# A change to a kernel

A Trainium2 kernel in raw Bass. Each change is traced through the code before it is run; then its result is given, and at the end why.

## The inputs

From the reference program:

~~~python
D_MODEL = 1024
BATCH = 1
SEQ = 512
DEPTH = 1
HEAD_DIM = D_MODEL // 16
RET_HEADS = 8
NSA_HEADS = 8
NSA_KV_GROUPS = 2
HEADS_PER_GROUP = NSA_HEADS // NSA_KV_GROUPS
RET_WIDTH = RET_HEADS * HEAD_DIM
NSA_WIDTH = NSA_HEADS * HEAD_DIM
MIX_WIDTH = RET_WIDTH + NSA_WIDTH
KV_WIDTH = NSA_KV_GROUPS * HEAD_DIM
RET_CHUNK = 128
RET_ROPE_BASE = 10000.0
NSA_ROPE_BASE = 500000.0
ROPE_DIM = HEAD_DIM // 4
CMP_BLOCK = 32
CMP_STRIDE = 16
CMP_HIDDEN = 256
SLC_BLOCK = 64
SLC_TOPK = 16
WINDOW = 512
NSA_QBLK = 64
NEG = -1e30
BIG = 1e9
EPS = 1e-6
SPLITS = (RET_WIDTH, RET_WIDTH, RET_WIDTH, RET_WIDTH, NSA_WIDTH, 6 * KV_WIDTH, 3 * NSA_HEADS, NSA_WIDTH)
PROJ_WIDTH = sum(SPLITS)
MEM_LEN = 256
CONV_CH = 512
CONV_GROUPS = 8
CONV_WIDTH = 3
MOBA_HEADS = 8
MOBA_HEAD_DIM = 64
MOBA_WIDTH = MOBA_HEADS * MOBA_HEAD_DIM
MOBA_BLOCK = 256
MOBA_TOPK = 3
MOBA_QCHUNK = 16
MEM_HEADS = 4
MEM_HEAD_DIM = 128
MEM_WIDTH = MEM_HEADS * MEM_HEAD_DIM
N_BRANCH = 3
IN_COLS = sum(IN_SPLITS)
def setup_inputs(seed=0):
    out = dict(first_inputs(seed))
    for name, value in second_inputs(seed + 1).items():
        if name != "x":
            out[name + "_2"] = value
    return out
def setup_inputs(seed=0):
    import zlib
    import numpy as np
    out = dict(_drawn_inputs(seed))
    spreads = {}
    factors = {'g_post': 2.691,
     'cmp_pe_k': 8.0,
     'cmp_pe_v': 6.545,
     'g_mix_2': 3.185,
     'b_gate_2': 8.0,
     'conv_b_2': 26.444,
     'moba_q_gain_2': 32.975,
     'moba_k_gain_2': 32.206,
     'g_mem_2': 8.0,
     'memq_gain_2': 8.0,
     'memk_gain_2': 8.0,
     'g_ffn_2': 16.209,
     'ffn_conv_b_2': 22.848}
    for name, (base, spread) in spreads.items():
        noise = np.random.default_rng([zlib.crc32(name.encode()), seed]).standard_normal(out[name].shape)
        drawn = base * np.exp(spread * noise) if base else spread * noise
        out[name] = __import__('jax').numpy.asarray(drawn.astype(out[name].dtype))
    for name, factor in factors.items():
        out[name] = (out[name] * factor).astype(out[name].dtype)
    return out
~~~

## The kernel

This version passes the check below. Parts that the changes do not touch are left out, as marked.

~~~python
from contextlib import ExitStack
import numpy as np
import concourse.bass as bass
from concourse import mybir
ALU = mybir.AluOpType
ACT = mybir.ActivationFunctionType
F32 = mybir.dt.float32
F32R = mybir.dt.float32r
BF16 = mybir.dt.bfloat16
I32 = mybir.dt.int32
AX_X = mybir.AxisListType.X
P = 128
S = 512
D = 1024
NT = S // P
H = 8
DH = 64
MEM = 256
MH, MDH = 4, 128
KT = D // P
NCMP = 31
DFF = 2816
EPS = 1e-6
NEG = -1e30
TWO_PI_A = 6.28125
TWO_PI_B = float(np.float32(np.float16(2 * np.pi - TWO_PI_A)))
TWO_PI_C = float(2 * np.pi - TWO_PI_A - TWO_PI_B)
ROUND = 12582912.0
NF_RET, NF_NSA = 32, 8
NF = NF_RET + NF_NSA
C_INV, C_VSC, C_XI, C_TRI = 0, NF, NF + 8, NF + 16
C_ID = C_TRI + P
C_DEC = C_ID + P
C_CMPB = C_DEC + 4
C_ROW = C_CMPB + NT * 32
CST = C_ROW + NT
N_CONST, N_PARAM = 5, 2
COLS = (("b_ada", 24), ("g_pre", 8), ("g_post", 8), ("b_gate", 24), ("conv_w", 12), ("conv_b", 4), ("gq", 1),
        ("gk", 1), ("gmq", 1), ("gmk", 1), ("ffw", 88), ("cpe", 32), ("ca", 8), ("cb", 8), ("cg", 8), ("eps", 1),
        ("epsg", 1))
N_COLS = sum(n for _, n in COLS[:12])
def columns(a):
    tile = lambda v: v.reshape(-1, P).T
    pair = lambda v: np.tile(v, 2)[:, None]
    parts = [tile(a["b_ada"][0]), tile(a["g_pre"][0]), tile(a["g_post"][0]), tile(a["b_gate_2"]),
             tile(a["conv_w_2"].reshape(-1)), tile(a["conv_b_2"]), pair(a["moba_q_gain_2"]),
             pair(a["moba_k_gain_2"]), a["memq_gain_2"][:, None], a["memk_gain_2"][:, None],
             tile(a["ffn_conv_w_2"].reshape(-1)), tile(a["ffn_conv_b_2"]), tile(a["cmp_pe_k"].reshape(-1)),
             tile(a["cmp_pe_v"].reshape(-1))]
    return np.ascontiguousarray(np.concatenate(parts, axis=1))
def constants():
    c = np.zeros((P, CST), np.float32)
    f = np.float32
    c[:, C_INV:C_INV + NF_RET] = np.power(f(10000.0), -np.arange(NF_RET, dtype=f) / f(NF_RET))
    c[:, C_INV + NF_RET:C_INV + NF] = np.power(f(500000.0), -np.arange(NF_NSA, dtype=f) / f(NF_NSA))
    log_g = np.log1p(-np.power(2.0, -5.0 - np.arange(H)))
    p = np.arange(P)
    c[:, C_VSC:C_VSC + H] = np.exp(-(p[:, None] + 1.0) * log_g)
    even_odd = [0, 2, 4, 6, 1, 3, 5, 7]
    c[:, C_XI:C_XI + H] = np.exp((p[:, None] + 1.0) * log_g[even_odd])
    c[:, C_TRI:C_TRI + P] = p[:, None] <= p[None, :]
    for h in range(H):
        c[(h % 2) * DH:(h % 2) * DH + DH, C_DEC + h // 2] = np.exp(P * log_g[h])
    c[:, C_ID:C_ID + P] = np.eye(P, dtype=f)
    for t in range(NT):
        for n in range(32):
            ok = (n < NCMP) & (16 * n + 31 <= t * P + p)
            c[:, C_CMPB + t * 32 + n] = np.where(ok, 0.0, NEG)
        c[:, C_ROW + t] = (t * P + p >= 31)
    return c
PANELS1 = [
    ("N1", 2560, 512), ("N2", 3072, 280), ("NQ", 2048, 512), ("RQ", 0, 512), ("RK", 512, 512),
    ("RV", 1024, 512), ("NG", 3352, 512), ("RG", 1536, 512)]
PANELS2 = [("Q", "A", 1536), ("K", "A", 2048), ("V", "A", 2560), ("QM", "A", 3072),
           ("CC", "B", 512), ("CX", "B", 1024), ("CB", "B", 0)]
GATE0 = 3584
FFN_GROUPS = [4, 4, 4, 4, 4, 2]
class Plan:
    def __init__(self):
        self.beats, self.steps, self.units, self.src = [], [], [], []
    def panel(self, name, form, cols, srcs, tiles=4, base=0, n=512, **more):
        first = len(self.beats)
        for i, s in enumerate(srcs):
            self.units.append(s)
            for j in range(tiles):
                self.beats.append(dict(name=name, form=form, u=len(self.units) - 1, j=j, n=n,
                                       first=i == 0, last=i == len(srcs) - 1,
                                       kts=[(base[i] + q, q) for q in range(4)], steps=[], mid=[],
                                       unit_first=j == 0, bank=j, **more))
        return first
    def step(self, start, mid=False, **s):
        s["k"], s["place"] = len(self.steps), (start, bool(mid))
        self.steps.append(s)
        self.beats[start]["mid" if mid else "steps"].append(s["k"])
        return s["k"]
def segments(family):
    for a in range(0, H, 4):
        for e in range(2):
            for h in (a + e, a + e + 2):
                yield [(h, 3, 0)]
                yield [(h, 0, 0), (h, 2, P)]
            yield [(a + e, 1, 0), (a + e + 2, 1, 2 * P)]
def spread(pl, todo, b, mid, last, last_mid, also=()):
    places = []
    while (b, -mid) <= (last, -last_mid):
        places.append((b, mid))
        b, mid = (b, 0) if mid else (b + 1, 1)
    free = [p for p in places if not (p[1] == 0 and (p[0], 1) in also)]
    n = 0
    for place in places:
        if place in free:
            i = free.index(place)
            while n < len(todo) and n * len(free) // len(todo) <= i:
                pl.step(place[0], mid=bool(place[1]), **todo[n])
                n += 1
        if place in also:
            pl.step(place[0], mid=bool(place[1]), **also[place])
        if pl.steps[-1]["place"] != (place[0], bool(place[1])):
            pl.step(place[0], mid=bool(place[1]), kind="nop")
def make_plan():
    pl = Plan()
    step, beats = pl.step, pl.beats
    b0 = {}
    for name, c0, n in PANELS1:
        b0[name] = pl.panel(name, "A", c0, [("w_in", 512 * i, c0, n) for i in range(2)], base=[0, 4], n=n)
    def turns(name, to, nb, last=True):
        for j in range(NT):
            b = b0[name] + 4 + j
            step(b + 1, mid=True, kind="tr", to=to, j=j, nb=nb, beat=b)
            if j < NT - 1 or last:
                step(b + 1, kind="nop")
    def nop(b, mid=True):
        step(b, mid=mid, kind="nop")
    turns("N1", "n1", 4)
    nop(b0["N2"] + 1)
    turns("N2", "n2", 2, last=False)
    nop(b0["NQ"], 0)
    step(b0["NQ"] + 1, mid=True, kind="gp", c=0)
    step(b0["NQ"] + 1, kind="gp", c=1)
    nop(b0["NQ"] + 2)
    pl.cmv = step(b0["NQ"] + 2, kind="cmv")
    nop(b0["NQ"] + 3)
    step(b0["NQ"] + 4, mid=True, kind="hid")
    step(b0["NQ"] + 4, kind="kct")
    turns("NQ", "nq", 4, last=False)
    step(b0["RQ"], kind="gates")
    nop(b0["RQ"] + 1)
    todo = [dict(kind="cmp", j=t) for t in range(NT)]
    for br in range(2):
        todo += [dict(kind="sm", fam="nsa", br=br, segs=s) for s in segments("nsa")]
    also = {}
    for name in ("RQ", "RK"):
        for j in range(NT):
            b = b0[name] + 4 + j
            also[b + 1, 1] = dict(kind="tr", to=name.lower(), j=j, nb=4, beat=b)
    spread(pl, todo, b0["RQ"] + 1, 0, b0["NG"] + 2, 0, also)
    nop(b0["NG"] + 3)
    nop(b0["NG"] + 3, 0)
    ng, rg = b0["NG"] + 4, b0["RG"]
    for i in range(NT):
        step(ng + i, mid=True, kind="ret", j=i // 2, half=i % 2)
        step(ng + i, kind="trh", src="att", j=i, kt=12, beat=ng + i, flip=0)
    nth = NT
    for i, mid, kinds in ((0, 1, ("ret",)), (0, 0, (0,)), (1, 1, ("ret",)), (1, 0, ("ret", 1)), (2, 1, ("ret",)),
                          (2, 0, (2,)), (3, 1, ("nop", "nop")), (3, 0, (3,)), (4, 1, ("nop",))):
        for kind in kinds:
            if kind == "ret":
                step(rg + i, mid=bool(mid), kind="ret", j=nth // 2, half=nth % 2)
                nth += 1
            elif kind == "nop":
                nop(rg + i, mid)
            else:
                step(rg + i, mid=bool(mid), kind="gn", j=kind)
    wo = [pl.panel("WO", "A", c, [("w_out", 512 * i, 512 * c, 512) for i in (1, 0)], base=[12, 8], c=c)
          for c in range(2)]
    for j in range(NT):
        step(wo[0] + j, kind="trh", src="ret", j=j, kt=8, beat=b0["RG"] + 4 + j)
        nop(wo[0] + j + 1)
    nop(wo[0] + 4, 0)
    for j in range(2):
        step(wo[0] + 5 + j, mid=True, kind="mnorm", j=j)
        nop(wo[0] + 5 + j, 0)
    for i in range(2):
        for half in range(2):
            step(wo[0] + 8 + i, mid=half == 0, kind="trh", src="mem", j=i, half=half, kt=4 * half)
    nop(wo[0] + 10)
    nop(wo[0] + 10, 0)
    mk = pl.panel("MK", "A", 0, [("w_mem", 512 * i, 0, 512) for i in range(2)], tiles=2, base=[0, 4])
    mv = pl.panel("MV", "A", 1, [("w_mem", 512 * i, 512, 512) for i in range(2)], tiles=2, base=[0, 4])
    w4 = wo[1] + 4
    def j1(j):
        return dict(kind="j1", j=j, beat=w4 + j)
    def j2(j):
        return dict(kind="j2", j=j, which=0)
    def th(j, half):
        return dict(kind="trh", src="x", j=j, half=half, kt=8 + 4 * half)
    def qn(j):
        return dict(kind="qn", src="MK", j=j, nh=MH, beat=mk + 2 + j)
    def tr(j):
        return dict(kind="tr", to="mk", j=j, nb=4, beat=mk + 2 + j)
    idle = dict(kind="nop")
    at, mid = w4, False
    for s in (j1(0), idle, j1(1), j2(0), j1(2), j2(1), j1(3), th(0, 0), th(0, 1), j2(2), th(1, 0), th(1, 1), j2(3),
              th(2, 0), th(2, 1), th(3, 0), th(3, 1), qn(0), tr(0), qn(1), tr(1), idle, idle):
        step(at, mid=mid, **s)
        at, mid = (at, False) if mid else (at + 1, True)
    assert at <= mv + 4
    e0 = {}
    for name, form, c0 in PANELS2:
        e0[name] = pl.panel(name, form, c0, [("w_in_2", 512 * i, c0, 512) for i in range(2)], base=[8, 12])
    for name in ("Q", "K", "QM"):
        for j in range(NT):
            b = e0[name] + 4 + j
            step(b, kind="qn", src=name, j=j, nh=MH if name == "QM" else H, beat=b)
            step(b + 1, mid=True, kind="tr", to=name, j=j, nb=4, beat=b)
        nop(b + 1, 0)
        nop(b + 2)
    branches = [("conv", 0, 0), ("mem", 2, 4), ("moba", 1, 0)]
    g0 = {}
    for i, (name, gi, base) in enumerate(branches):
        for c in range(2):
            col = GATE0 + D * gi + 512 * c
            g0[name, c] = pl.panel("G", "B", col, [("w_in_2", 512 * q, col, 512) for q in range(2)],
                                   base=[8, 12], gi=gi, c=c)
            pl.panel("B", "B", c, [("w_br_" + name, 0, 512 * c, 512)], base=[base], i=i, c=c)
    todo = []
    for t in range(NT):
        todo += [dict(kind="sm", fam="mem", segs=[(2 * a, t, 0), (2 * a + 1, t, MEM)]) for a in range(2)]
        todo += [dict(kind="nop"), dict(kind="trh", src="ymem", j=t, kt=4)]
    todo += [dict(kind="sm", fam="moba", segs=s) for s in segments("moba")]
    todo += [dict(kind="nop")] * 3
    at = g0["conv", 0] + 6
    spread(pl, todo, e0["CC"] + 1, 0, at, 0)
    todo = [dict(kind="trh", src="ymoba", j=t, kt=0) for t in range(NT)] + [dict(kind="nop")] * 2
    assert at < g0["conv", 0] + 8
    at = g0["mem", 0]
    while todo:
        step(at, **todo.pop(0))
        at += 1
    w2 = [pl.panel("WY", "A", c, [("w_o", 512 * i, 512 * c, 512) for i in range(2)], base=[4, 8], c=c)
          for c in range(2)]
    w4 = w2[1] + 4
    def th2(j):
        return [dict(kind="trh", src="x2", j=j, half=half, kt=(12, 0)[half]) for half in range(2)]
    def n2(j):
        return [dict(kind="j2", j=j, which=1, beat=w4 + j)]
    for at, mid, todo in ((0, 0, n2(0)), (1, 0, n2(1)), (2, 0, th2(0)[:1] + n2(2)),
# ... lines 248 to 250 left out
    def up(g):
        act, ch, n = (4, 8)[g % 2], sum(FFN_GROUPS[:g]), FFN_GROUPS[g] * P
        if FFN_GROUPS[g] == 4:
            for name, c0 in (("UA", 0), ("UB", DFF)):
                pl.panel(name, "B", 0, [("w_up", 512 * i, c0 + ch * P, n) for i in range(2)], base=[12, 0], ch=ch,
                         act=act)
        else:
            f = pl.panel("UX", "B", 0, [("w_up2", 512 * i, ch * P, n) for i in range(2)], base=[12, 0], ch=ch,
                         act=act, packed=True)
            for b in beats[f:]:
                b["name"] = "UA" if b["j"] < 2 else "UB"
    def down(g):
        act, ch = (4, 8)[g % 2], sum(FFN_GROUPS[:g]) * P
        if FFN_GROUPS[g] == 4:
            for c in range(2):
                pl.panel("DN", "A", c, [("w_down", ch, 512 * c, 512)], base=[act], c=c, final=False)
        else:
            pl.units.append(("w_down2", ch, 0, 0))
            for c in range(2):
                for j in range(NT):
                    beats.append(dict(name="DN", form="A", u=len(pl.units) - 1, j=j, n=512, first=True, last=True,
                                      kts=[(act + q, 2 * q + c) for q in range(2)], steps=[], mid=[], bank=j,
                                      unit_first=c == 0 and j == 0, c=c, final=True))
    up(0)
    for g in range(1, len(FFN_GROUPS)):
# ... lines 276 to 281 left out
def has(s, phase):
    kind = s["kind"]
    return phase in {
        "nop": (), "tr": ("turn", "take"), "gp": ("turn", "take"), "trh": ("turn", "take"), "cmv": ("rows",),
        "hid": ("scores", "probs", "turn", "take"), "kct": ("turn", "take"), "gates": ("probs",),
        "cmp": ("scores", "rows", "probs", "turn", "take", "values", "out"),
        "sm": ("scores", "rows", "probs", "turn", "take", "values", "out"),
        "ret": ("scores", "rows", "turn", "take", "values", "out") if s.get("j") != 3 else
        ("scores", "rows", "values", "out"),
        "gn": ("rows", "probs", "norm"), "mnorm": ("probs", "norm"), "j1": ("probs", "norm"), "j2": ("probs", "norm"),
        "qn": ("rows", "probs", "norm"),
    }[kind]
def finish_plan(pl):
    pl.count = {}
# ... lines 296 to 300 left out
        pl.count[phase] = at
# ... lines 302 to 323 left out
    pl.unit_end = {}
# ... lines 325 to 339 left out
    pl.src_of_beat = {}
    pl.src_mem = {}
# ... lines 342 to 358 left out
def kib(arena, a, n):
    return arena[:, a * 256:(a + n) * 256]
def build(nc, t_in, out):
    pl = make_plan()
    beats, steps, units, count = pl.beats, pl.steps, pl.units, pl.count
    NU = len(units)
    with ExitStack() as ctx:
        def sb(name, shape, dt=F32):
            return ctx.enter_context(nc.sbuf_tensor(name, shape, dt))
        def ps(name):
            return ctx.enter_context(nc.psum_tensor(name, [P, 512], F32))
        def sem(name):
            return ctx.enter_context(nc.semaphore(name))
        raw = sb("raw", [P, 2, 2048])
        w_hi = sb("w_hi", [P, 2, 4, 512], F32R)
        w_lo = sb("w_lo", [P, 2, 4, 512], F32R)
# ... lines 375 to 381 left out
        rope_s = sb("rope_s", [P, 5, NF])
        gp = sb("gp", [P, D])
        cols = sb("cols", [P, sum(n for _, n in COLS)])
        w2s = sb("w2s", [P, 2, 2, DH])
# ... lines 386 to 390 left out
        def view(start, size, pat=None, **kw):
            v = kib(arena, start, size)
            return v.rearrange(pat, **kw) if pat else v
# ... lines 394 to 402 left out
        cblk = view(48, 8, "p (v g n) -> p v g n", v=2, g=2)
        cmv = view(56, 8, "p (v m g n) -> p v m g n", v=2, m=16, g=2)
        kvT = view(68, 4, "p (v n) -> p v n", v=2)
        rqT = view(16, 8, "p (b n) -> p b n", b=4)
# ... lines 407 to 441 left out
        x1_dram = nc.dram_tensor("x1_scratch", [S, D], F32).ap()
        CI = {}
# ... lines 444 to 487 left out
        out_saved = sem("out_saved")
        raw_in = [sem(f"raw_in{i}") for i in range(2)]
        hi_ready = sem("hi_ready")
        lo_ready = sem("lo_ready")
        beat_done = sem("beat_done")
        scores_ready = sem("scores_ready")
# ... lines 494 to 502 left out
        evac_dve = sem("evac_dve")
        ready_dve = sem("ready_dve")
        ready_act = sem("ready_act")
        ready_pe = sem("ready_pe")
        pair_act = sem("pair_act")
        chain_dve = sem("chain_dve")
        chain_act = sem("chain_act")
        pair_n = {}
        n = 0
        for b in beats:
            if b["last"] and b["name"] in ("NG", "RG", "UA"):
                n += 1
                pair_n[b["b"]] = n
        def wait_beat(eng, b):
            eng.wait_ge(beat_done, b + 1)
        def wait_evac(eng, b):
            if beats[b]["evac"] == "act":
                eng.wait_ge(evac_act, beats[b]["evac_n"])
            else:
                eng.wait_ge(evac_dve, beats[b]["evac_n"])
        def wait_taken(eng, k):
            if has(steps[k], "norm"):
                eng.wait_ge(normed, count["norm"][k])
            elif steps[k]["kind"] == "sm":
                eng.wait_ge(taken_act, count["take_act"][k])
            else:
                eng.wait_ge(taken_dve, count["take_dve"][k])
        def in_pt(s):
            return has(s, "turn") and (s["kind"] != "trh" or s["src"] in ("ymem", "ymoba"))
        def turn_bank(s):
            return pt if in_pt(s) else sc[score_bank(s)]
        def score_bank(s):
            return (s["k"] + s.get("flip", s["kind"] == "trh")) % 2
        def wait_probs_slot(eng, k):
            if k >= 2 and steps[k - 2]["kind"] in ("sm", "cmp", "hid"):
                eng.wait_ge(turned, count["turn"][k - 2])
        def wait_region(eng, kt, upto):
            for b in reversed(beats[:upto + 1]):
                if any(a == kt for a, _ in b["kts"]):
                    wait_beat(eng, b["b"])
                    return
        writers = {}
        for s in steps:
            if s["kind"] == "trh":
                for q in range(4):
                    writers.setdefault(s["kt"] + q, []).append((s["in_beat"], "step", s["k"], s["j"]))
        for b in beats:
            if b["last"]:
                if b["name"] == "CB":
                    b["act_kt"] = 0 + b["j"]
                elif b["name"] == "B" and b["i"] == 2:
                    b["act_kt"] = (4 if b["c"] == 0 else 8) + b["j"]
                elif b["name"] == "UB":
                    b["act_kt"] = b["act"] + b["j"] - (2 if b.get("packed") else 0)
                else:
                    continue
                writers.setdefault(b["act_kt"], []).append((b["b"], "beat", b["b"], b["j"]))
        waited = {}
        def wait_activations(pe, b):
            if b["b"] < 2 * NT:
                pe.wait_ge(h_taken, b["b"] + 1)
            for kind in ("step", "beat"):
                found = [w[2] for a, _ in b["kts"] for w in writers.get(a, []) if w[0] < b["b"] and w[1] == kind and
                         (kind == "beat" or b["form"] == "B" or w[3] == b["j"])]
                if found and max(found) > waited.get(kind, -1):
                    waited[kind] = max(found)
                    if kind == "step":
                        wait_taken(pe, max(found))
                    else:
                        wait_evac(pe, max(found))
        DVE_TAB, DVE_RMS, DVE_X = 1, 2, 3
        eps_ready = sem("eps_ready")
        h_taken = sem("h_taken")
        stage_ready = sem("stage_ready")
        stage_high = sem("stage_high")
        xbank = [*pj, *sc, pt, po]
        with nc.Block() as block:
            @block.sync
            def _(sp):
                n = 0
                which = consts_in
                def load(dst, s):
                    nonlocal n
                    n += 16
                    sp.dma_start(dst, s).then_inc(which, 16)
                load(cst[:], t_in["cst"])
                load(posi[:, 0:4], t_in["positions"].rearrange("a (t p) -> p (a t)", p=P))
                load(cols[:, 0:N_COLS], t_in["cols"])
                for g in range(2):
                    load(posi[32 * g:32 * g + NCMP, 4:5],
                         t_in["positions"][0, 31:512].rearrange("(n s) -> n s", s=1)[0:481:16])
                sp.dma_start(crow, t_in["c"].broadcast_to([P, D])).then_inc(crow_in, 16)
                sp.dma_start(x0, t_in["x"].rearrange("a (t p) d -> p (a t) d", p=P)).then_inc(x_in, 16)
                ada = t_in["ada_t"].rearrange("(c m p) k -> p c m k", m=2, p=P)
                def load_ada(i):
                    sp.dma_start(ada_t[:, ada_slot[i]], ada[:, ada_chunk[i]]).then_inc(ada_in[ada_slot[i]], 16)
                for i in range(8):
                    if i >= 4:
                        sp.wait_ge(ada_used, i - 3)
                    if i == 4:
                        sp.dma_start(raw[:, 0], t_in["weights"][0]).then_inc(raw_in[0], 16)
                    if i == 7:
                        sp.dma_start(raw[:, 1], t_in["weights"][1]).then_inc(raw_in[1], 16)
                    load_ada(i)
                for i in range(8, 12):
                    if i >= 10:
                        sp.wait_ge(ada_used, 8)
                    load_ada(i)
                assert n == 16 * N_CONST
                which = params_in
                for v, kv in enumerate("kv"):
                    load(w2s[:, v], t_in["cmp_w2_" + kv].rearrange("a (m p) n -> p (a m) n", p=P))
                assert n == 16 * (N_CONST + N_PARAM)
                wst = t_in["weights"]
                with sp.Fori(1, NU // 2) as i:
                    for s in range(2):
                        sp.wait_ge(lo_ready, i * 4 - 2 + 2 * s)
                        sp.dma_start(raw[:, s], wst[bass.ds(i * 2 + s, 1)].rearrange("a p n -> p (a n)")).then_inc(
                            raw_in[s], 16)
                if NU % 2:
                    sp.wait_ge(lo_ready, 2 * NU - 4)
                    sp.dma_start(raw[:, 0], wst[NU - 1]).then_inc(raw_in[0], 16)
                for j in range(NT):
                    b = [b for b in beats if b["name"] == "DN" and b["final"] and b["c"] == 1 and b["j"] == j][0]
                    wait_evac(sp, b["b"])
                    sp.dma_start(out.rearrange("a (t p) d -> p (a t) d", p=P)[:, j], x2[:, j]).then_inc(out_saved, 16)
                sp.wait_ge(out_saved, 16 * NT)
            @block.gpsimd
            def _(pool):
                def low(s, n):
                    for half in range(2):
                        pool.wait_ge(hi_ready, n + half - 1)
                        z = slice(2 * half, 2 * half + 2)
                        nc.gpsimd.tensor_tensor(w_lo[:, s, z].rearrange("p k n -> p (k n)"),
                                                raw[:, s, 1024 * half:1024 * half + 1024],
                                                w_hi[:, s, z].rearrange("p k n -> p (k n)").bitcast(F32),
                                                ALU.subtract).then_inc(lo_ready, 1)
                def h_low(n):
                    half, j = divmod(n, NT)
                    pool.wait_ge(stage_high, n + 1)
                    kt, q = slice(4 * half, 4 * half + 4), slice(P * j, P * j + P)
                    nc.gpsimd.tensor_tensor(a_lo[:, kt, q], stage[:, n % 4], a_hi[:, kt, q].bitcast(F32),
                                            ALU.subtract).then_inc(h_taken, 1)
                h_low(0)
                low(0, 2)
                for n in range(1, NT):
                    h_low(n)
                low(1, 4)
                for n in range(NT, 2 * NT):
                    h_low(n)
                with pool.Fori(1, NU // 2) as i:
                    for s in range(2):
                        low(s, i * 4 + 2 + 2 * s)
                if NU % 2:
                    low(0, 2 * NU)
            @block.tensor
            def _(pe):
                for n in range(2 * NT):
                    half, j = divmod(n, NT)
                    pe.wait_ge(ready_act, j + 3)
                    for q in range(4):
                        mm = pe.transpose(xbank[n][:, P * q:P * q + P],
                                          x0[:, j, 512 * half + P * q:512 * half + P * q + P], ident)
                    mm.then_inc(ready_pe, 1)
                def projection(b):
                    if b["unit_first"]:
                        pe.wait_ge(lo_ready, 2 * b["u"] + 1)
                    if b["first"]:
                        if b["bank_prev"] is not None:
                            if beats[b["bank_prev"]]["name"] in ("NG", "RG"):
                                pe.wait_ge(pair_act, pair_n[b["bank_prev"]])
                            else:
                                wait_evac(pe, b["bank_prev"])
                    wait_activations(pe, b)
                    s = b["u"] % 2
                    n = b["n"]
                    dst = pj[b["bank"]][:, 0:n] if b["form"] == "A" else pj[b["bank"]][:]
                    last = len(b["kts"]) - 1
                    for i, (a, q) in enumerate(b["kts"]):
                        if i == (last + 1) // 2:
                            for k in b["mid"]:
                                step(k)
                        if b["unit_first"] and q == 2:
                            pe.wait_ge(lo_ready, 2 * b["u"] + 2)
                        if b["form"] == "A":
                            st = (a_hi[:, a, P * b["j"]:P * b["j"] + P], a_lo[:, a, P * b["j"]:P * b["j"] + P])
                            mv = (w_hi[:, s, q, 0:n], w_lo[:, s, q, 0:n])
                        else:
                            st = (w_hi[:, s, q, P * b["j"]:P * b["j"] + P], w_lo[:, s, q, P * b["j"]:P * b["j"] + P])
                            mv = (a_hi[:, a], a_lo[:, a])
                        for z, (x, y) in enumerate(((0, 0), (0, 1), (1, 0))):
                            mm = pe.matmul(dst, st[x], mv[y], start=b["first"] and i == 0 and z == 0,
                                           stop=b["last"] and i == last and z == 2)
                    mm.then_inc(beat_done, 1)
                bank_user = {}
                def wait_score_bank(k):
                    n = score_bank(steps[k])
                    p = bank_user.get(n)
                    if p is not None:
                        if steps[p]["kind"] == "trh":
                            wait_taken(pe, p)
                        elif has(steps[p], "probs"):
                            pe.wait_ge(probs_ready, count["probs"][p])
                        else:
                            pe.wait_ge(rows_ready, count["rows"][p])
                    else:
                        pe.wait_ge(h_taken, 2 * NT)
                    bank_user[n] = k
                def heads(s, h):
                    if s["fam"] == "mem":
                        return (slice(0, P), qmT[:, h], kmT[:, h], vm[:, :, MDH * h:MDH * h + MDH])
                    p = slice(DH * (h % 2), DH * (h % 2) + DH)
                    if s["fam"] == "moba":
                        return p, qT[:, h // 2], kT[:, h // 2], vmo[:, :, DH * h:DH * h + DH]
                    g = h // 4
                    v = (vsel, vwin)[s["br"]]
                    return p, nqT[:, h // 2], ncT[:, 2 * s["br"] + g], v[:, :, DH * g:DH * g + DH]
                def ready_inputs(k):
                    s = steps[k]
                    to = {"nsa": "nq", "mem": "QM", "moba": "QM"}.get(s.get("fam")) or {"cmp": "nq", "ret": "rk"}[
                        s["kind"]]
                    wait_taken(pe, max(p for p in range(k) if steps[p].get("to") == to))
                    names = {"sm": {"nsa": "NQ", "moba": "V", "mem": "MV"}.get(s.get("fam")), "ret": "RV",
                             "cmp": "NQ"}.get(s["kind"])
                    bb = [b for b in beats if b["name"] == names and b["last"]][-1]
                    wait_evac(pe, bb["b"])
                def scores(k):
# ... lines 730 to 734 left out
                    if s["kind"] == "hid":
                        pe.wait_ge(rows_ready, count["rows"][pl.cmv])
                        pe.wait_ge(w1_in, 32)
                        for v in range(2):
                            for m in range(2):
                                o = (2 * v + m) * 64
                                for q in range(16):
                                    mm = pe.matmul(dst[:, o:o + 64], w1[:, v, q, P * m:P * m + P],
                                                   cmv[:, v, q].rearrange("p g n -> p (g n)"),
                                                   start=q == 0, stop=q == 15)
                    elif s["kind"] == "cmp":
                        ready_inputs(k)
                        for c in range(H // 2):
                            mm = pe.matmul(dst[:, 64 * c:64 * c + 64], nqT[:, c, P * s["j"]:P * s["j"] + P],
                                           kcT[:, c // 2].rearrange("p e n -> p (e n)"), start=True, stop=True)
                    elif s["kind"] == "ret":
                        ready_inputs(k)
                        p = slice(DH * s["half"], DH * s["half"] + DH)
                        q = slice(P * s["j"], P * s["j"] + P)
                        for c in range(4):
                            mm = pe.matmul(dst[:, P * c:P * c + P], rkT[p, c, q], rqT[p, c, q], start=True,
                                           stop=True)
                    else:
                        ready_inputs(k)
                        for h, t, o in s["segs"]:
                            p, q, kk, _ = heads(s, h)
                            n = MEM if s["fam"] == "mem" else P * (t + 1)
                            mm = pe.matmul(dst[:, o:o + n], q[p, P * t:P * t + P], kk[p, 0:n], start=True,
                                           stop=s["fam"] == "mem")
                            if s["fam"] != "mem":
                                mm = pe.matmul(dst[:, o + n - P:o + n], idb[:], maskb[:], start=False, stop=True)
                    mm.then_inc(scores_ready, 1)
                def turn(k):
# ... lines 768 to 773 left out
                    else:
                        for p in range(k - 1, -1, -1):
                            if in_pt(steps[p]):
                                wait_taken(pe, p)
                                break
                    if kind == "gp":
                        pe.wait_ge(ready_dve, DVE_X)
                        for q in range(4):
                            mm = pe.matmul(pt[:, P * q:P * q + P], gate[:, 4 * s["c"] + q], ident, start=True,
                                           stop=True)
                    elif kind == "tr":
                        for p in range(k - 1, k - 4, -1):
# ... lines 786 to 826 left out
                    elif kind == "ret":
                        e = DH * s["half"]
                        for c in range(4):
                            z = slice(P * c + e, P * c + e + DH)
                            mm = pe.matmul(pt[e:e + DH, DH * c:DH * c + DH], rk[:, s["j"], z], rv[:, s["j"], z],
                                           start=True, stop=True)
                    else:
                        pe.wait_ge(probs_ready, count["probs"][k])
# ... lines 835 to 841 left out
                def values(k):
# ... lines 843 to 851 left out
                    if s["kind"] == "ret":
# ... lines 853 to 857 left out
                        for c in range(4):
                            d = po[:, DH * c:DH * c + DH]
                            if s["j"]:
                                pe.matmul(d, rqT[e:e + DH, c, P * s["j"]:P * s["j"] + P],
                                          Rst[e:e + DH, s["j"] % 2, c], start=True, stop=False)
                            mm = pe.matmul(d, pret[:, s["nth"] % 4, P * c:P * c + P],
                                           rv[:, s["j"], P * c + e:P * c + e + DH], start=s["j"] == 0, stop=True)
                    elif s["kind"] == "cmp":
                        wait_taken(pe, k)
                        for g in range(2):
                            mm = pe.matmul(po[:, 256 * g:256 * g + 256], probT[:, k % 2, P * g:P * g + P],
                                           vbd[:, g].rearrange("p r n -> p (r n)"), start=True, stop=True)
                    else:
                        wait_taken(pe, k)
# ... lines 872 to 881 left out
                def step(k):
                    scores(k)
                    if k >= 3:
                        values(k - 3)
                    if k >= 2:
                        turn(k - 2)
# ... lines 888 to 892 left out
            def _(act):
                marks = {}
                def link(ins):
                    marks["c"] = marks.get("c", 0) + 1
                    ins.then_inc(chain_act, 1)
                    act.wait_ge(chain_act, marks["c"])
                def done(ins, s, key):
                    marks[key] = marks.get(key, 0) + 1
                    ins.then_inc(s, 1)
                    act.wait_ge(s, marks[key])
                A = nc.scalar.activation
                def high(u, half):
                    if half == 0:
                        act.wait_ge(raw_in[u % 2], 16 * (u // 2 + 1))
                        if u >= 2:
                            wait_beat(act, pl.unit_end[u - 2])
                    done(A(w_hi[:, u % 2, 2 * half:2 * half + 2].rearrange("p k n -> p (k n)"),
                           raw[:, u % 2, 1024 * half:1024 * half + 1024], ACT.Copy), hi_ready, "hi")
                act.wait_ge(crow_in, 16)
                done(A(crow, crow, ACT.Silu), ready_act, "r")
# ... lines 913 to 989 left out
                def take(k):
                    s = steps[k]
                    if s["kind"] not in ("sm", "trh"):
                        return
                    act.wait_ge(turned, count["turn"][k])
                    if s["kind"] == "trh":
                        wait_region(act, s["kt"], s["in_beat"] - s["mid"])
                        done(A(a_hi[:, s["kt"]:s["kt"] + 4, P * s["j"]:P * s["j"] + P],
                               turn_bank(s)[:].rearrange("p (b n) -> p b n", b=4), ACT.Copy), high_taken, "h")
                        return
                    done(A(probT[:, k % 2], pt[:], ACT.Copy), taken_act, "t")
                def step(k):
                    probs(k)
                    if k >= 2:
                        take(k - 2)
                        s = steps[k - 2]
                        if s["kind"] == "tr" and s["to"] == "n1" and s["j"] == NT - 1:
                            wait_taken(act, k - 2)
                            for l in range(2):
                                for g in range(2):
                                    act.dma_start(cblk[DH * l:DH * l + DH, :, g, 0:S - l],
                                                  kvT[DH * g:DH * g + DH, :, l:S]).then_inc(gather_in, 16)
                last_nsa = max(s["k"] for s in steps if s.get("fam") == "nsa")
                for b in beats:
                    if b["unit_first"] and b["u"] >= 1 and b["u"] + 1 < NU:
                        high(b["u"] + 1, 0)
                    for k in b["mid"]:
                        step(k)
                    if b["unit_first"] and b["u"] >= 1 and b["u"] + 1 < NU:
                        high(b["u"] + 1, 1)
                    name = b["name"]
                    if name == "N2" and b["last"] and b["j"] == 0:
                        act.wait_ge(ada_used, 11)
                        for v, kv in enumerate("kv"):
                            act.dma_start(w1[:, v], t_in["cmp_w1_" + kv].rearrange("a (m p) n -> p (a m) n", p=P)
                                          ).then_inc(w1_in, 16)
                    if b["last"]:
# ... lines 1027 to 1071 left out
                    if name == "RG" and b["last"] and b["j"] == 3:
                        last_ret = max(s["k"] for s in steps if s["kind"] == "ret")
                        act.wait_ge(out_taken, count["out"][last_ret])
                        act.dma_start(g_mem_row, t_in["g_mem_2"].rearrange("(a d) -> a d", a=1).broadcast_to([P, D])
                                      ).then_inc(gmem_in, 16)
                        act.dma_start(memr, t_in["mem_2"].rearrange("a (t p) d -> p (a t) d", p=P)).then_inc(mem_in, 16)
                    if name == "WO" and b["first"] and b["c"] == 0 and b["j"] == 0:
                        p = max(s["k"] for s in steps if s["kind"] == "trh" and s["src"] == "att")
                        wait_taken(act, p)
                        act.dma_start(g_row, t_in["g_mix_2"].rearrange("(a d) -> a d", a=1).broadcast_to([P, D])
                                      ).then_inc(grow_in, 16)
                    if name == "WY" and b["first"] and b["c"] == 0 and b["j"] == 0:
                        act.dma_start(g_row, t_in["g_ffn_2"].rearrange("(a d) -> a d", a=1).broadcast_to([P, D])
                                      ).then_inc(grow_in, 16)
                    if name == "WO" and b["last"] and b["c"] == 0 and b["j"] == 0:
                        wait_evac(act, max(q["b"] for q in beats if q["name"] == "RG"))
                        act.dma_start(x1, t_in["x"].rearrange("a (t p) d -> p (a t) d", p=P)).then_inc(xres_in, 16)
                    if name == "MV" and b["last"] and b["j"] == 1:
                        p = max(s["k"] for s in steps if s["kind"] == "j1")
# ... lines 1091 to 1097 left out
            def _(dve):
                V = nc.vector
                marks = {}
                def link(ins):
                    marks["c"] = marks.get("c", 0) + 1
                    ins.then_inc(chain_dve, 1)
                    dve.wait_ge(chain_dve, marks["c"])
                def done(ins, s, key):
                    marks[key] = marks.get(key, 0) + 1
                    ins.then_inc(s, 1)
                    dve.wait_ge(s, marks[key])
                def split(kt, q, value, s, key):
                    link(V.tensor_copy(a_hi[:, kt, q], value))
                    done(V.tensor_tensor(a_lo[:, kt, q], value, a_hi[:, kt, q].bitcast(F32), ALU.subtract), s, key)
# ... lines 1112 to 1134 left out
                def adaln(i):
                    s, c = ada_slot[i], ada_chunk[i]
                    dve.wait_ge(ada_in[s], 16 * ada_slot[:i + 1].count(s))
                    for m in range(2):
                        col = CI[("cb", "ca", "cg")[c // 4]][:, 2 * (c % 4) + m:2 * (c % 4) + m + 1]
                        ins = V.tensor_tensor_reduce(out=ada_t[:, s, m], in0=ada_t[:, s, m], in1=crow,
                                                     scale=1.0, scalar=0.0, op0=ALU.mult, op1=ALU.add,
                                                     accum_out=col)
                    done(ins, ada_used, "ada")
# ... lines 1144 to 1166 left out
                def gate_chunk(i):
                    adaln(i)
                    if i == 11:
                        link(V.tensor_tensor(CI["cg"], CI["cg"], CI["b_ada"][:, 16:24], ALU.add))
                        link(V.tensor_tensor(CI["cg"], CI["cg"], CI["g_post"], ALU.mult))
                        link(V.tensor_copy(gate, CI["cg"].unsqueeze(2).broadcast_to([P, KT, P])))
                        link(V.memset(kcT.rearrange("p g e n -> p (g e n)"), 0.0))
                        done(V.memset(vbd.rearrange("p g r n -> p (g r n)"), 0.0), ready_dve, "r")
                def rotate(dst, s, nh, w, half, c, sn, scale_first=None):
                    a = s[:, :, 0:2 * half].rearrange("p h (t f) -> p h t f", t=2)
                    n = nh * 2 * half
                    np_ = s.shape[0]
                    bc = c.unsqueeze(1).unsqueeze(1).broadcast_to([np_, nh, 2, half])
                    bs = sn.unsqueeze(1).unsqueeze(1).broadcast_to([np_, nh, 2, half])
                    tc_ = tmp[0:np_, 0, 0:n].rearrange("p (h t f) -> p h t f", h=nh, t=2)
                    ts_ = tmp[0:np_, 1, 0:n].rearrange("p (h t f) -> p h t f", h=nh, t=2)
                    V.tensor_tensor(tc_, a, bc, ALU.mult)
                    link(V.tensor_tensor(ts_, a, bs, ALU.mult))
                    V.tensor_tensor(dst[:, :, 0:half], tc_[:, :, 0], ts_[:, :, 1], ALU.subtract)
                    return V.tensor_tensor(dst[:, :, half:2 * half], ts_[:, :, 0], tc_[:, :, 1], ALU.add)
                def h3(ap, w):
                    return ap.rearrange("p (h d) -> p h d", d=w)
                def src_slot(b):
                    s = pl.src_of_beat[b["b"]]
                    if s["slot_prev"] is not None:
                        dve.wait_ge(turned, count["turn"][s["slot_prev"]])
                    return src[:, s["slot"]], s["slot"]
                def evacuate(b):
# ... lines 1195 to 1200 left out
                    def e(ins):
                        done(ins, evac_dve, "e")
# ... lines 1203 to 1210 left out
                    elif name == "N2":
# ... lines 1212 to 1217 left out
                        e(V.tensor_copy(glog[:, j], bank[:, 256:280]))
                    elif name == "NQ":
                        t, _ = src_slot(b)
                        link(V.tensor_copy(t, bank[:]))
# ... lines 1222 to 1290 left out
                def rows(k):
# ... lines 1292 to 1295 left out
                    if kind == "sm":
                        dve.wait_ge(scores_ready, count["scores"][k])
                        for i, (h, t, o) in enumerate(s["segs"]):
                            n = MEM if s["fam"] == "mem" else P * (t + 1)
                            ins = V.tensor_reduce(nmax[:, k % 4, i:i + 1], sc[k % 2][:, o:o + n], AX_X, ALU.max,
                                                  negate=True)
                        done(ins, rows_ready, "s")
                    elif kind == "cmp":
# ... lines 1304 to 1311 left out
                    elif kind == "ret":
# ... lines 1313 to 1318 left out
                        done(V.tensor_tensor(pret[:, s["nth"] % 4].rearrange("p (h n) -> p h n", h=4),
                                             sc[k % 2][:].rearrange("p (h n) -> p h n", h=4),
                                             tri.unsqueeze(1).broadcast_to([P, 4, P]), ALU.mult), rows_ready, "s")
                    elif kind == "cmv":
                        dve.wait_ge(gather_in, 64)
                        dve.wait_ge(turned, count["turn"][max(p for p in range(k) if steps[p]["kind"] == "gp")])
                        link(V.memset(cmv.rearrange("p v m g n -> p (v m g) n")[:, :, NCMP:32], 0.0))
                        for v in range(2):
                            for g in range(2):
                                for a in range(2):
                                    blk = cblk[:, v, g].rearrange("p (n m l) -> p m n l", m=8, l=2)
                                    ins = V.tensor_tensor(
                                        cmv[:, v, 8 * a:8 * a + 8, g, 0:NCMP], blk[:, :, a:a + NCMP, 0],
                                        cpe[:, v, 8 * a:8 * a + 8].unsqueeze(2).broadcast_to([P, 8, NCMP]), ALU.add)
                        done(ins, rows_ready, "s")
# ... lines 1334 to 1386 left out
                def take(k):
# ... lines 1388 to 1391 left out
                    def f(ins):
                        done(ins, taken_dve, "t")
# ... lines 1394 to 1396 left out
                    p4 = pt[:].rearrange("p (b n) -> p b n", b=4)
                    if kind == "gp":
                        f(V.tensor_copy(gp[:, 512 * s["c"]:512 * s["c"] + 512], pt[:]))
                    elif kind == "tr":
                        to = s["to"]
# ... lines 1402 to 1449 left out
                def normalise(k):
# ... lines 1451 to 1463 left out
                    elif kind == "j1":
# ... lines 1465 to 1468 left out
                        y = yo[:, s["j"]]
                        link(V.scalar_tensor_tensor(y, y, rms, gp[:], ALU.mult, ALU.mult))
                        done(V.tensor_tensor(x1[:, s["j"]], x1[:, s["j"]], y, ALU.add), normed, "n")
                    elif kind == "j2":
# ... lines 1473 to 1486 left out
                def step(k):
                    if k >= 1:
                        normalise(k - 1)
                    if k >= 2 and steps[k - 2]["kind"] == "cmp":
                        dve.wait_ge(probs_ready, count["probs"][k - 2])
                        link(V.reduce_sum((rs8, rs8_odd)[k % 2],
                                          prob[:, k % 2, 0:256].rearrange("p (h n) -> p h n", h=H), axis=AX_X))
                    rows(k)
                    if k >= 3:
                        outputs(k - 3)
                    if k >= 2:
                        take(k - 2)
                for b in beats:
# ... lines 1500 to 1504 left out
                    if b["name"] == "N2" and b["first"] and b["j"] < 3:
                        gate_chunk(8 + b["j"])
                    if b["name"] == "NQ" and b["first"] and b["j"] == 0:
                        gate_chunk(11)
def pack(unit, w):
    name, r, c, n = unit
    u = np.zeros((P, 4, 512), np.float32)
    if name == "w_up2":
        for i, c0 in enumerate((c, DFF + c)):
            u[:, :, n * i:n * i + n] = w["w_up"][r:r + 512, c0:c0 + n].reshape(4, P, n).transpose(1, 0, 2)
    elif name == "w_down2":
        u[:] = w["w_down"][r:r + 2 * P].reshape(2, P, 2, 512).transpose(1, 0, 2, 3).reshape(P, 4, 512)
    else:
        u[:, :, 0:n] = w[name][r:r + 512, c:c + n].reshape(4, P, n).transpose(1, 0, 2)
    return u.reshape(P, 2048)
_INS = ["x", "c", "positions", "cmp_w1_k", "cmp_w2_k", "cmp_w1_v", "cmp_w2_v", "mem_2", "g_mem_2",
        "g_mix_2", "g_ffn_2"]
def kernel(**inputs):
    import concourse.bacc as _bacc
    from concourse.bass_utils import run_bass_kernel_spmd as _run
    a = {k: np.asarray(v) for k, v in inputs.items()}
    w = {"w_in": a["w_in"][0], "w_out": a["w_out"][0], "w_mem": a["w_mem_kv_2"], "w_in_2": a["w_in_2"],
         "w_br_conv": a["w_br_conv_2"], "w_br_mem": a["w_br_mem_2"], "w_br_moba": a["w_br_moba_2"],
         "w_o": a["w_o_2"], "w_up": a["w_up_2"], "w_down": a["w_down_2"]}
    arrays = {k: np.ascontiguousarray(a[k]) for k in _INS}
    arrays["weights"] = np.stack([pack(u, w) for u in make_plan().units])
    arrays["ada_t"] = np.ascontiguousarray(a["w_ada"][0].T)
    arrays["cols"] = columns(a)
    arrays["cst"] = constants()
    nc = _bacc.Bacc("TRN2", target_bir_lowering=False, num_devices=1)
    t_in = {}
    named = {}
    for name, v in arrays.items():
        named[f"in_{name}"] = v
        t_in[name] = nc.dram_tensor(f"in_{name}", v.shape, mybir.dt.from_np(v.dtype), kind="ExternalInput").ap()
    out = nc.dram_tensor("out", (1, S, D), F32, kind="ExternalOutput").ap()
    with nc.allow_non_contiguous_dma(reason="small per-channel columns"):
        build(nc, t_in, out)
    r = _run(nc, [named], core_ids=[0])
    return r.results[0]["out"]
~~~

## The check

Each version is built for the chip and then run in the instruction-level simulator with its race detector on. The run must end, and the outputs must be finite and agree with the reference within bounds. A version can fail by a data race, a semaphore race, a deadlock, NaN or inf, wrong values, a read of memory that it has not written, or a refusal by the build. The simulator fills memory that was never written with NaN and refuses most reads of bytes that still belong to an earlier tile.

## Change 1, to the kernel above

~~~diff
--- before.py
+++ after.py
@@ -135,9 +135,9 @@
     nop(b0["N2"] + 1)
     turns("N2", "n2", 2, last=False)
     nop(b0["NQ"], 0)
-    step(b0["NQ"] + 1, mid=True, kind="gp", c=0)
-    step(b0["NQ"] + 1, kind="gp", c=1)
-    nop(b0["NQ"] + 2)
+    nop(b0["NQ"] + 1)
+    step(b0["NQ"] + 1, kind="gp", c=0)
+    step(b0["NQ"] + 2, mid=True, kind="gp", c=1)
     pl.cmv = step(b0["NQ"] + 2, kind="cmv")
     nop(b0["NQ"] + 3)
     step(b0["NQ"] + 4, mid=True, kind="hid")
@@ -605,7 +605,9 @@
                         sp.dma_start(raw[:, 1], t_in["weights"][1]).then_inc(raw_in[1], 16)
                     load_ada(i)
                 for i in range(8, 12):
-                    if i >= 10:
+                    if i == 10:
+                        sp.wait_ge(lo_ready, 2)
+                        sp.dma_start(raw[:, 0], t_in["weights"][2]).then_inc(raw_in[0], 16)
                         sp.wait_ge(ada_used, 8)
                     load_ada(i)
                 assert n == 16 * N_CONST
@@ -614,7 +616,9 @@
                     load(w2s[:, v], t_in["cmp_w2_" + kv].rearrange("a (m p) n -> p (a m) n", p=P))
                 assert n == 16 * (N_CONST + N_PARAM)
                 wst = t_in["weights"]
-                with sp.Fori(1, NU // 2) as i:
+                sp.wait_ge(lo_ready, 4)
+                sp.dma_start(raw[:, 1], wst[3]).then_inc(raw_in[1], 16)
+                with sp.Fori(2, NU // 2) as i:
                     for s in range(2):
                         sp.wait_ge(lo_ready, i * 4 - 2 + 2 * s)
                         sp.dma_start(raw[:, s], wst[bass.ds(i * 2 + s, 1)].rearrange("a p n -> p (a n)")).then_inc(
~~~

### Trace

1. Hunks in order.
 - Plan hunk: around beat `b0["NQ"]`, the order "gp 0, gp 1, nop, cmv" becomes "nop, gp 0, gp 1, cmv". It touches step numbers, PSUM bank `pt`, the semaphores `turned`, `taken_dve` and `rows_ready`, and the buffers `gp`, `gate`, `cmv`.
 - First sync hunk: before ada chunk 10, a wait for `lo_ready` 2 and a load of `weights[2]` into `raw[:, 0]`, with `raw_in[0]`. The old `if i >= 10` wait for `ada_used` 8 is kept at i == 10 only.
 - Second sync hunk: a wait for `lo_ready` 4 and a load of `wst[3]` into `raw[:, 1]`, with `raw_in[1]`. The `Fori` starts at 2 instead of 1.

2. Step numbers. Let c be the number of the cmv step.
 - Before: gp 0 = c-3, gp 1 = c-2, nop = c-1, cmv = c.
 - After: nop = c-3, gp 0 = c-2, gp 1 = c-1, cmv = c.
 - The total number of steps is equal, so c and every later k stay the same, and score bank parity (`k % 2`) of later steps does not move.
 - Places after the change: nop in the middle of NQ+1, gp 0 in the end list of NQ+1, gp 1 in the middle of NQ+2, cmv in the end list of NQ+2. Mid comes before end within a beat, so issue order agrees with k.

3. Is `gate` ready for the gp turns? `gate_chunk(11)` runs on VectorE at the beat NQ+0, and its last `done` raises `ready_dve`; PE waits with `pe.wait_ge(ready_dve, DVE_X)` in the gp branch. The turn of gp 0 is issued in PE's `step(c)`, now at NQ+2, later than before. It closes on that wait.

4. Who waits for the gp turns? VectorE's cmv branch has `dve.wait_ge(turned, count["turn"][max(p for p in range(k) if steps[p]["kind"] == "gp")])`. The maximum is now c-1, gp 1, so the count includes gp 0 and gp 1. Question: on which step does PE issue the turn of c-1, and what must it have first?

5. PE's `step(k)` is `scores(k)`, `values(k - 3)`, `turn(k - 2)`. So:
 - `turn(c-2)` (gp 0) is issued in PE step c.
 - `turn(c-1)` (gp 1) is issued in PE step c+1, the nop in the middle of NQ+3.
 PE does not wait on cmv's rows before hid's scores, at step c+2 (`pe.wait_ge(rows_ready, count["rows"][pl.cmv])`), so PE reaches step c+1 without needing cmv.

6. What `turn(c-1)` waits for: in the printed part of `turn`, `for p in range(k - 1, -1, -1): if in_pt(steps[p]): wait_taken(pe, p); break`. `in_pt` is true for kind "gp", because `has(s, "turn")` holds and the kind is not "trh". The branch condition over this `else` is left out, but the gp branch writes `pt[:, P * q:P * q + P]`, and this loop is the guard for `pt`. The first p found for gp 1 is c-2, gp 0. `wait_taken` for a gp step has no norm phase and is not "sm", so it is `eng.wait_ge(taken_dve, count["take_dve"][c-2])`.

7. Who raises `taken_dve` for gp 0? VectorE's `take(c-2)`, through `f(V.tensor_copy(gp[:, 512 * s["c"]:...], pt[:]))` with `done(ins, taken_dve, "t")`. VectorE's `step(k)` calls `normalise(k - 1)`, then `rows(k)`, then `outputs(k - 3)`, then `take(k - 2)`. Thus `take(c-2)` belongs to VectorE `step(c)`, and it comes after `rows(c)` in that same step.

8. Hand run around c:
 - VectorE step c-1 (gp 1): no rows for gp; `take(c-3)` is a nop.
 - PE step c: `turn(c-2)` needs the previous `pt` user, the n2 turn with j = 3, which VectorE took some steps earlier; it issues and raises `turned` to T.
 - VectorE step c: `rows(c)` waits for `turned` >= T+1, the count of gp 1. It stops here with T.
 - PE step c+1: `turn(c-1)` waits for `taken_dve` of gp 0. That increment lies behind VectorE's stopped wait.
 Each waits for the other: PE for `take(c-2)`, VectorE for `turn(c-1)`. Only PE's turn of gp 1 supplies the missing `turned` count, and only VectorE's take of gp 0 supplies the missing `taken_dve` count, given each count is cumulative over its phase as `has` lists it.

9. Does the old order show the same cycle? There gp 1 = c-2 and gp 0 = c-3. `take(c-3)` ran in VectorE step c-1, before `rows(c)`, and `turn(c-2)` ran in PE step c. So the cmv wait was met. The dropped nop between gp 1 and cmv was the distance that kept them apart. Could reordering of an engine queue break the new cycle? The Trainium skill gives VectorE as strict FIFO, and TensorE as pulling only weight loads ahead while matmuls stay in program order; the take is a later instruction on VectorE behind a blocking wait, so it cannot pass.

10. Sync, unit 2 into `raw[:, 0]`: is the buffer free? Unit 0 is read by ScalarE's `high(0, half)` and by GpSimd's `low(0, 2)`. Each low half waits for its `hi_ready` count (1, then 2) and then raises `lo_ready`, so `lo_ready` 2 means both readers finished. The loop's first trip formerly waited `i * 4 - 2` = 2 for the same load. No overwrite follows.

11. Does moving that wait ahead of chunk 10 create a cycle? `lo_ready` 2 needs `h_low(0)`, which waits for `stage_high` 1, and `high(0, ...)`. Chunks 0 to 9 have been issued by then. `adaln` calls for 8, 9 and 10 sit at N2 and 11 at NQ, so the remaining eight (0 to 7) belong to the prologue before the first beats; ScalarE's and VectorE's prologue lines are left out, but chunks 10 and 11 feed the gate columns, as `gate_chunk` shows. No printed line ties `stage_high` to chunk 10. It appears closed.

12. The `ada_used` 8 wait is dropped at i = 11, but SP executed it at i = 10 and the semaphore only grows in the printed lines. It closes.

13. Unit 3: `lo_ready` 4 comes from `low(1, 4)`, whose halves wait for `hi_ready` 3 and 4, so unit 1's readers are finished. The loop formerly waited `1*4 - 2 + 2` = 4. For i = 2, s = 0 the wait is 6, which is unit 2's low done, and s = 1 gives 8. A middle trip i = 10 loads units 20 and 21 after 38 and 40. Trip counts and the odd tail `lo_ready, 2 * NU - 4` stay as before. `raw_in` increments are 16 per unit per slot in unit order, and each earlier DMA's full count was consumed before `hi_ready`, so two DMAs do not share a semaphore in flight.

14. Forecast. The two sync hunks keep the same waits before the same writes, only earlier in the SP stream. The plan hunk puts gp 1 directly before cmv. VectorE's `rows(cmv)` then waits for the turn of gp 1, PE's turn of gp 1 waits for the take of gp 0, and that take follows `rows(cmv)` on VectorE. This does not depend on timing, so the run is expected to stop near beat NQ+3, before any output is written. The left-out condition in `turn` is the one unseen point.

Verdict before the run: it deadlocks (chance of passing: 3 in 100).

### Result

The version deadlocked.

~~~text
DeadlockException: Deadlock detected!
simulate(): machine quiescent with 16 timeline(s) still parked — deadlock:
  core 0 I-11506: parked on SemWait { wait: SyncWait { sync_type: semaphore, id: 124, ant_name: Some("lo_ready"), wait_mode: sem_ge_reg, wait_value: None, wait_reg: Some("SP_tmp_91") }, receive_overhead_ns: 0 }
  core 0 I-158: parked on SemWait { wait: SyncWait { sync_type: semaphore, id: 123, ant_name: Some("hi_ready"), wait_mode: sem_ge_reg, wait_value: None, wait_reg: Some("Pool_tmp_155") }, receive_overhead_ns: 35 }
  core 0 I-525: parked on SemWait { wait: SyncWait { sync_type: semaphore, id: 132, ant_name: Some("taken_dve"), wait_mode: sem_ge_imm, wait_value: Some(9), wait_reg: None }, receive_overhead_ns: 12 }
  core 0 I-7092: parked on SemWait { wait: SyncWait { sync_type: semaphore, id: 125, ant_name: Some("beat_done"), wait_mode: sem_ge_imm, wait_value: Some(20), wait_reg: None }, receive_overhead_ns: 8 }
  core 0 I-9074: parked on SemWait { wait: SyncWait { sync_type: semaphore, id: 127, ant_name: Some("turned"), wait_mode: sem_ge_imm, wait_value: Some(10), wait_reg: None }, receive_overhead_ns: 7 }
[cut]
~~~

## Trying a fix

Step 8 found it: eight `tr` turns precede, so gp 0 is ninth and gp 1 tenth. `I-525` (`taken_dve` 9) is PE's turn of gp 1; `I-9074` (`turned` 10) is VectorE's `rows` for cmv. A step must separate gp 1 from cmv; the following nop can.

~~~diff
--- before.py
+++ after.py
@@ -139,6 +139,6 @@
     step(b0["NQ"] + 1, kind="gp", c=0)
     step(b0["NQ"] + 2, mid=True, kind="gp", c=1)
-    pl.cmv = step(b0["NQ"] + 2, kind="cmv")
-    nop(b0["NQ"] + 3)
+    nop(b0["NQ"] + 2, 0)
+    pl.cmv = step(b0["NQ"] + 3, mid=True, kind="cmv")
     step(b0["NQ"] + 4, mid=True, kind="hid")
     step(b0["NQ"] + 4, kind="kct")
~~~

With cmv at c+1, VectorE takes gp 0 in step c, PE turns gp 1 in step c+1, and `rows` for cmv then gets its count. Step totals and the number of hid stay. The risk is hid now following cmv directly: its scores on PE wait for cmv's rows, but those need only the turn issued one PE step earlier. The message shows SP already at a register wait, past both early loads. Left-out lines keep some doubt. Chance of passing: 90 in 100.

The patched version passed the check.

The run confirms that the changed step order ends with right outputs; it was not run on a chip. The patch cures the cycle and keeps gp 0 and gp 1 one step later. It gives up the spare step between cmv and hid. The forecast's "those need only the turn issued one PE step earlier" is false: cmv's rows also wait for `gather_in` 64. "A step must separate gp 1 from cmv" is too strict: by the printed lines a nop between gp 0 and gp 1 would also let VectorE take gp 0 in the step before cmv (not run). The two sync hunks passed with it and were not tested alone.

## Why change 1 failed

An engine must not wait for another engine's work when that work needs something queued behind the wait. Here `rows(k)` runs before `take(k - 2)`, and the turn of gp 1 waits for the take of gp 0, so gp 0 has to be at least three steps ahead of cmv. In the original order a nop gave that distance. The unmet waits come from the code, and the Trainium skill calls VectorE's queue strict FIFO, so a chip would hang too (not run).

The trace in hindsight. The forecast was right, and steps 7 and 8 decided it. Step 13 says, falsely, that trip counts stay as before, but `sp.Fori(2, NU // 2)` runs one trip fewer, the trip that the two hoisted loads replace; this did not bear on the verdict. Step 14's "only earlier in the SP stream" holds for the load of `weights[2]` alone; the load of `wst[3]` keeps its place behind the `w2s` loads. Its "the one unseen point" is false too, since step 11 also rested on left-out lines. Step 6 rested on left-out lines of `turn`, and the parked wait on `taken_dve` supports its reading. Step 11 rested on unseen prologue lines; the wait on `SP_tmp_91`, a register value, stands in the SP loop, since SP's other waits for `lo_ready` take constants, so both hoisted loads and chunks 10 and 11 had been issued. The patched version keeps both sync hunks and passed, so they were not a fault.

To carry over. When steps of a software pipeline are reordered, check for each wait on a later phase of an earlier step whether the work that phase needs is queued behind the wait on the same engine; here cmv needed one more step between itself and gp 0, whose take the turn of gp 1 waits for.
